# A change to a kernel

A Trainium2 kernel in Tile. Each change is traced through the code before it is run; then its result is given, and at the end why.

## The inputs

From the reference program:

~~~python
D_MODEL = 1024
BATCH = 1
SEQ = 256
DEPTH = 2
N_MIXERS = 2
N_A_LAYERS = (DEPTH + 1) // 2
N_B_LAYERS = DEPTH // 2
D_FF = ((8 * D_MODEL // 3 + 127) // 128) * 128
CHUNK = 128
A_DIM = 2 * D_MODEL
A_HEADS = 8
A_HEAD_DIM = A_DIM // A_HEADS
POOL_WINDOWS = (2, 4, 8, 16)
B_GROUPS = len(POOL_WINDOWS)
B_DIM = D_MODEL
B_GROUP_DIM = B_DIM // B_GROUPS
EPS = 1e-6
_first_inputs = first_inputs
_narrow_inputs = first_inputs
DEPTH_2 = 1
MLA_HEADS = 8
MLA_Q_RANK = 256
MLA_KV_RANK = 128
MLA_NOPE = 64
MLA_ROPE = 32
MLA_V = 64
ROPE_THETA = 10000.0
DSA_HEADS = 8
DSA_KV_HEADS = 2
DSA_HEAD_DIM = 64
IDX_HEADS = 8
IDX_DIM = 32
IDX_TOPK_MAX = 256
N_EXPERTS = 32
TOP_K = 4
D_EXPERT = D_MODEL
SWIGLU_ALPHA = 1.702
SWIGLU_LIMIT = 7.0
NORM_EPS = 1e-6
NEG_INF = -1e30
Q_BLOCK = 128
MOE_BLOCK = 128
MIX_WIDTH = MLA_HEADS * MLA_V + DSA_HEADS * DSA_HEAD_DIM
IN_WIDTH = sum(IN_SPLITS)
DEPTH_3 = 1
CHUNK_3 = 64
SB_HEAD_DIM = 64
SB_HEADS = D_MODEL // 128
SSM_WIDTH = D_MODEL // 2
def setup_inputs(seed=0):
    out = dict(first_inputs(seed))
    for name, value in second_inputs(seed + 1).items():
        if name != "x":
            out[name + "_2"] = value
    for name, value in third_inputs(seed + 2).items():
        if name != "x":
            out[name + "_3"] = value
    return out
def setup_inputs(seed=0):
    import zlib
    import numpy as np
    out = dict(_drawn_inputs(seed))
    spreads = {}
    factors = {'b_ada_2': 7.181,
     'g_pre_mix_2': 8.0,
     'g_post_mix_2': 8.0,
     'g_pre_ffn_2': 8.0,
     'g_post_ffn_2': 24.262,
     'g_q_a_2': 8.0,
     'g_kv_a_2': 8.0,
     'w_q_b_2': 4.879,
     'b_router_2': 8.0,
     'b_mlp1_2': 27.789,
     'b_mlp2_2': 64.0,
     'norm_mix_pre_3': 2.737,
     'norm_mix_post_3': 3.339,
     'b_gate_3': 26.876,
     'ssm_a_re_3': 64.0,
     'ssm_a_im_3': 44.136,
     'ssm_log_dt_3': 53.48,
     'ssm_b_re_3': 64.0,
     'ssm_b_im_3': 64.0,
     'ssm_c_re_3': 64.0,
     'ssm_c_im_3': 63.392,
     'ssm_b_glu_3': 39.221,
     'norm_xa_pre_3': 3.504,
     'norm_xa_post_3': 3.411,
     'norm_ffn_post_3': 3.904,
     'ffn_conv_b_3': 8.0}
    for name, (base, spread) in spreads.items():
        noise = np.random.default_rng([zlib.crc32(name.encode()), seed]).standard_normal(out[name].shape)
        drawn = base * np.exp(spread * noise) if base else spread * noise
        out[name] = jnp.asarray(drawn.astype(out[name].dtype))
    for name, factor in factors.items():
        out[name] = (out[name] * factor).astype(out[name].dtype)
    return out
~~~

## The kernel

This version passes the check below. Parts that the changes do not touch are left out, as marked.

~~~python
import itertools
import math
from contextlib import ExitStack, contextmanager
import numpy as np
import concourse.bass as bass
import concourse.tile as tile
from concourse import mybir
from concourse.masks import make_identity
from concourse._compat import with_exitstack
F32 = mybir.dt.float32
F32R = mybir.dt.float32r
I32 = mybir.dt.int32
# ... lines 13 to 31 left out
FILLS = (0, 4), (4, 5), (5, 7), (7, 8)
MANUAL = ("mix3", "attn", "pool", "xa")
class Net:
    def __init__(self, ctx, tc, I):
        self.ctx, self.tc, self.nc, self.I = ctx, tc, tc.nc, I
# ... lines 37 to 39 left out
        self.psum = pool("psum", 8, space=PSUM)
# ... lines 41 to 56 left out
    def rings(self, split, right=0, left=0):
# ... lines 58 to 60 left out
        if self.ring_size != split:
            if self.ring_scope is not None:
                self.ring_scope.close()
            self.ring_size = split
            self.ring_scope = ExitStack()
            if split:
                self.splitp = self.ring_scope.enter_context(self.tc.tile_pool(name=self.nm("splitp"), bufs=split, reuse_waits="tile"))
        self.turn_of = [self.splitp] * split
# ... lines 69 to 76 left out
        return self.psum.tile([P, 512], F32, tag="b", name=self.nm("b"))
# ... lines 78 to 93 left out
        at = 0
# ... lines 95 to 136 left out
    def split(self, hi, lo, src):
        a = self.nc.scalar.copy(hi, src)
        return a.ins, self.nc.vector.tensor_tensor(lo, src, hi.bitcast(F32), op=ALU.subtract).ins
    def table(self, name):
        self.tc.keep_in_program_order(self.nc.scalar.preload_act_table_set(name))
    @contextmanager
    def behind(self, instructions):
        with ExitStack() as scope:
            for x in instructions:
                scope.enter_context(self.tc.issue_after(x))
            yield
    def mm3(self, out, whi, wlo, xhi, xlo, start, stop):
        mm = self.nc.tensor.matmul
        mm(out, whi, xhi, start=start, stop=False, skip_group_check=True)
        mm(out, whi, xlo, start=False, stop=False, skip_group_check=True)
        mm(out, wlo, xhi, start=False, stop=stop, skip_group_check=True)
    def norm_begin(self):
        self.sums = self.small.tile([P, 2, T], F32, tag="sums", name=self.nm("sums"), bufs=1)
    def norm_parts(self, p, g):
        nc = self.nc
        for j in (2 * p, 2 * p + 1):
            x = self.xT[:, j, :]
            a = nc.scalar.activation(self.xhi[:, j, :], x, AF.Identity, scale=g[:, j:j + 1])
            b = nc.vector.scalar_tensor_tensor(self.xlo[:, j, :], x, g[:, j:j + 1], self.xhi[:, j, :].bitcast(F32),
                                               op0=ALU.mult, op1=ALU.subtract)
        if p == 0:
            self.begun = [a.ins, b.ins]
    def square(self, pool, p):
        nc = self.nc
        x = self.xT[:, 2 * p:2 * p + 2, :]
        if p == 0:
            nc.scalar.activation(self.sums, x, AF.Square)
            return
        sq = pool.tile([P, 2, T], F32, tag="sq", name=self.nm("sq"), bufs=2)
        nc.scalar.activation(sq, x, AF.Square)
        nc.gpsimd.tensor_tensor(self.sums, self.sums, sq, op=ALU.add)
    def add_up(self, acc, tail, update, nxt, pool, fill=()):
        nxt.begin()
        fill = list(fill)
        with self.in_order():
            for p in range(KT // 2 + nxt.lag):
                if p < KT // 2:
                    self.acc_tail(acc, tail, p)
                    update(p, self.xT[:, 2 * p:2 * p + 2, :])
                if p >= nxt.lag:
                    nxt.feed(p - nxt.lag, pool)
                    if p >= KT // 2 and fill:
                        fill.pop(0)()
    def acc_tail(self, acc, tail, p):
        done = lambda q, part, last: [self.acc_feed_n(acc, n, unit, x, False, last) for unit, x in part for n in (2 * q, 2 * q + 1)]
        if p == 0:
            done(0, tail[:-1], False)
            done(1, tail[:-1], False)
        elif p > 1:
            done(p, tail[:-1], False)
        done(p, tail[-1:], True)
# ... lines 193 to 200 stand in the diff
        ms = self.small.tile([P, 2], F32, tag="ms", name=self.nm("ms"))
        nc.vector.tensor_scalar(ms, ssq, 1.0 / n, EPS, op0=ALU.mult, op1=ALU.add)
        r2 = self.small.tile([P, 2], F32, tag="r2", name=self.nm("r2"))
        self.powered = nc.gpsimd.tensor_tensor(r2, ms, self.mhalf[:, 0:2], op=ALU.pow).ins
        return r2
    def rstd_start(self):
        ps = self.bank()
        for z in range(2):
            for h in range(2):
                self.nc.tensor.matmul(ps[:, h:h + 1], self.sums[:, z, h * P:(h + 1) * P], self.ones,
                                      start=z == 0 and h == 0, stop=z == 1, skip_group_check=True)
        return self.rstd_tok(ps[:, 0:2], D)
    def rstd_end(self, r2):
        return self.columns_out(self.small, r2, "rb")
    def rstd(self):
        r2 = self.rstd_start()
        return self.rstd_end(r2), r2
    def columns(self, r):
        ps = self.bank()[:, :T]
        for h in range(2):
            self.nc.tensor.matmul(ps[:, h * P:(h + 1) * P], r[:, h:h + 1].to_broadcast([P, P]), self.ident,
                                  start=h == 0, stop=True, skip_group_check=True)
        return ps
    def columns_out(self, pool, r, tag):
        rb = pool.tile([P, T], F32, tag=tag, name=self.nm(tag))
        self.nc.scalar.copy(rb, self.columns(r))
        return rb
    def rstd_twice(self):
        nc = self.nc
        assert D == 32 * 32
        ms = self.small.tile([P, 4], F32, tag="ms2", name=self.nm("ms2"))
        r = self.small.tile([P, 4], F32, tag="r2x2", name=self.nm("r2x2"), bufs=1)
        ssq = self.ssq[:, 0:4].rearrange("p (h z) -> p z h", h=2)
        nc.vector.tensor_scalar(ms[:, 0:2], ssq[:, 0, :], 1.0 / D, EPS, op0=ALU.mult, op1=ALU.add)
        nc.vector.scalar_tensor_tensor(ms[:, 2:4], ms[:, 0:2], D * EPS, ssq[:, 1, :], op0=ALU.mult, op1=ALU.add)
        nc.gpsimd.tensor_tensor(r, ms, self.mhalf, op=ALU.pow)
        return r[:, 0:2], r[:, 2:4]
    def slot(self, dtype=F32):
        return self.rawp.tile([P, 2048], dtype, tag="raw", name=self.nm("raw"))
    def raw(self, src, k, n, load=True):
        t = self.slot()[:, :k * n].rearrange("p (k n) -> p k n", k=k)
        if load:
            self.nc.sync.dma_start(t, src.rearrange("(k p) n -> p k n", p=P))
        return t
    def unit(self, src, slot=False):
        hi, lo = self.parts(src.shape[1], src.shape[2], slot)
        self.latest = self.split(hi, lo, src)
        return hi, lo
    def parts(self, a, b, slot=False):
        if slot:
            t = self.slot(F32R).rearrange("p (z n) -> p z n", z=2)
        else:
            self.turn_of.append(self.turn_of.pop(0))
            t = self.turn_of[-1].tile([P, 2, 1024], F32R, tag="hi", name=self.nm("hi"))
        return tuple(t[:, z, :a * b].rearrange("p (a b) -> p a b", a=a) for z in range(2))
    def ahead(self, makers, n):
        todo, done = list(makers), []
        def get():
            while todo and len(done) <= n:
                done.append(todo.pop(0)())
            return done.pop(0)
        return get
    def lin_n(self, w, tiles, xhi, xlo, evac, n=2, wave=0, begin=None, late=0, units=(), between=None):
# ... lines 264 to 269 left out
        def unit(i, m, q, bb):
            if i not in raws:
                raws[i] = self.raw(w[:, tiles[i]:tiles[i] + m * P], k, m * P)
            return self.unit(raws[i][:, :, q * P:(q + bb) * P])
# ... lines 274 to 279 left out
        get = self.ahead([lambda a=a: unit(*a) for a in steps[len(units):]], n)
        waiting = []
        if wave:
            assert all(bb == 1 for *_, bb in steps)
            units = units or [get() for _ in range(wave)]
            ps = [self.bank() for _ in range((wave + 1) // 2)]
            view = lambda i: ps[i // 2][:, i % 2 * T:i % 2 * T + T]
            for kk in range(k):
                for i, (hi, lo) in enumerate(units):
# ... lines 289 to 293 left out
        for i, m, q, bb in steps[wave:]:
            hi, lo = get()
            for z in range(bb):
# ... lines 297 to 300 left out
                waiting.append((i + q + z, ps[:, :T]))
# ... lines 302 to 320 left out
    def ffn(self, w_in, w_out, nxt, side, pieces=False, ready=(), fill=()):
# ... lines 322 to 324 left out
        with self.tc.tile_pool(name=self.nm("ffna"), bufs=3) as ap_:
# ... lines 326 to 357 left out
            def first(j, k):
                if k == 0:
                    gu[j] = self.bank()
                for i, s in enumerate("gu"):
# ... lines 362 to 365 left out
            def act(j, rb):
# ... lines 367 to 374 left out
                self.split(hi, lo, s)
# ... lines 376 to 413 left out
    def sgu(self, w_in, w_s, b_s, w_out, vg, nxt):
        nc = self.nc
        A2 = 2048
        with self.tc.tile_pool(name=self.nm("sgu1"), bufs=1) as p1, \
# ... lines 418 to 438 left out
            get = self.ahead([lambda c=c, u=u: v_unit(c, u) for c in range(4) for u in range(4)], 4)
            for c in range(4):
                pv = [self.bank(), self.bank()]
                for u in range(4):
                    hi, lo = get()
# ... lines 444 to 464 left out
            def out(i):
# ... lines 466 to 471 left out
                else:
                    tail.append((unit, pend.pop(0)))
            def evac(n, ps):
# ... lines 475 to 488 left out
                self.split(hi, lo, g)
                pend.append((hi, lo))
# ... lines 491 to 496 left out
    def pool_mixer(self, w_in, w_grp, scale, w_out, nxt):
        nc = self.nc
        Z = 16
        with self.tc.tile_pool(name=self.nm("pm1"), bufs=1) as p1, \
# ... lines 501 to 515 left out
            def out(i):
# ... lines 517 to 522 left out
                else:
                    tail.append((unit, pend.pop(0)))
            def group(i):
                g = place[2 * i] // 2
                hi, lo = self.unit(grp[:, 2 * g:2 * g + 2, :])
                for z in range(2):
# ... lines 529 to 537 left out
                    pend.append((yhi, ylo))
# ... lines 539 to 542 left out
            def evac(i, ps):
# ... lines 544 to 563 left out
                self.split(qhi[:, n, :], qlo[:, n, :], m)
                for f, *a in after.get(i, ()):
# ... lines 566 to 570 left out
    def ada_jobs(self, scratch, c, w, b, mod):
# ... lines 572 to 589 left out
        def load():
            rows = self.small.tile([48, 4, P], F32, tag="adarow", name=self.nm("adarows"), bufs=1)
            got.append(rows)
# ... lines 593 to 626 left out
    def column(self, out, values, row):
# ... lines 628 to 630 left out
        for i, x in enumerate(values):
# ... lines 632 to 644 left out
    def softmax(self, pool, ps, scale, scales=None):
# ... lines 646 to 649 left out
        at = [sum(y.shape[1] for y in ps[:i]) for i in range(c + 1)]
        p = pool.tile([P, at[-1]], F32, tag="sm_p", name=self.nm("p"))
        out = [p[:, at[i]:at[i + 1]] for i in range(c)]
        for i, x in enumerate(ps):
# ... lines 654 to 656 left out
        for i, x in enumerate(ps):
# ... lines 658 to 691 left out
    def bias_parts(self, b1):
# ... lines 693 to 696 left out
        for c in range(4):
            r = slice(32 * c, 32 * c + 32)
            self.split(parts[r, 0, :].rearrange("p (q m) -> p q m", m=4), parts[r, 1, :].rearrange("p (q m) -> p q m", m=4),
# ... lines 700 to 707 left out
        slot = self.slot()
# ... lines 709 to 722 left out
    def attn2(self, V, mod, w_in, w_q_b, w_kv_b, w_o, nxt, mem):
# ... lines 724 to 729 left out
        with self.tc.tile_pool(name=self.nm("at2"), bufs=2) as p2:
# ... lines 731 to 743 left out
            def wide(*runs):
                hi, lo = self.parts(KT, sum(m for _, m in runs))
                o = 0
                for c, m in runs:
                    self.split(hi[:, :, o:o + m], lo[:, :, o:o + m], cols(c, m))
# ... lines 749 to 759 left out
            units = [wide((0, P)), wide((P, P)), wide((256, P)), wide((384, 32), (1440, 40))]
# ... lines 761 to 769 left out
            for k in range(KT):
                for i, (hi, lo) in enumerate(units):
# ... lines 772 to 786 left out
            for i, (hi, lo) in enumerate(((cq[:, 0, 0, :], cq[:, 1, 0, :]), (cq[:, 0, 1, :], cq[:, 1, 1, :]), (ckv[:, 0, :], ckv[:, 1, :]))):
# ... lines 788 to 834 left out
            for qt in range(2):
# ... lines 836 to 838 left out
                top.append(acc)
# ... lines 840 to 861 left out
            units = [wide((416 + 64 * i, 64), (672 + 64 * i, 64)) for i in range(4)]
            qraw = self.raw(w_q_b, 2, 768).rearrange("p k (h c) -> p k h c", h=8)
            def q_tile(h0, n, parts, i, of):
                hi, lo = (t[:, 2 * i:2 * i + 2, :].rearrange("p k (h c) -> p k h c", h=n) for t in of)
                o = 0
                for c, m in parts:
                    for k in range(2):
                        self.split(hi[:, k, :, o:o + m], lo[:, k, :, o:o + m], qraw[:, k, h0:h0 + n, c:c + m])
# ... lines 870 to 883 left out
            for z in range(2):
                hi, lo = (t[:, z] for t in of)
                self.split(hi.rearrange("p (h c) -> p h c", h=8), lo.rearrange("p (h c) -> p h c", h=8), kvraw[:, :, z, :])
# ... lines 887 to 928 left out
            def values(i):
                po = self.bank()
                for z, pT in enumerate(turned.pop(i)):
                    vv = [vm[:, kt, 64 * (2 * i + z):64 * (2 * i + z) + 64] if i < 4 else vd[:, kt, 64 * z:64 * z + 64] for kt in range(2)]
                    self.attn_sum(pT, vv, po[64 * z:64 * z + 64, :T])
                self.split(self.xhi[:, i, :], self.xlo[:, i, :], po[:, :T])
# ... lines 935 to 945 left out
            last = lambda i: nc.scalar.copy(qd[:, i, :], product(units[i]))
# ... lines 947 to 966 left out
            def out(i):
# ... lines 968 to 977 left out
                else:
                    tail.append((unit, x))
# ... lines 980 to 985 left out
            for i in range(2, KT):
                out(i)
        with self.tc.tile_pool(name=self.nm("at4"), bufs=2) as p4, self.tc.tile_pool(name=self.nm("at3"), bufs=2) as p3:
            fill = (), (), ()
            if mem:
                mem.new = lambda: p4.tile([P, 2, T], F32, tag="mk", name=self.nm("mk"), bufs=1)
                mem.split(4)
                mem.split(5)
                fill = [lambda: mem.key(4, 0, 4)], [lambda: mem.key(4, 4)], [lambda: mem.key(5)]
            self.post_norm(p3, acc, tail, V["g_post_mix"], col(2), nxt, fill)
            if mem:
                mem.key(6)
        outer.close()
    def post_norm(self, pool, acc, tail, g, gate=None, nxt=None, fills=((), (), ()), room=None):
        nc = self.nc
        gg = g
        if gate is not None:
            gg = pool.tile([P, KT], F32, tag="gg", name=self.nm("gg"))
            nc.vector.tensor_tensor(gg, g, gate, op=ALU.mult)
        ssq = self.bank()[:, 0:2]
        flat = lambda t: t.rearrange("p z t -> p (z t)")
        room = pool.tile([P, KT, T], F32, tag="pn", name=self.nm("pn"), bufs=1) if room is None else room
        part = [room[:, 2 * p:2 * p + 2, :] for p in range(KT // 2)]
        jobs = [list(x) for x in fills]
        done, self.begun = [], []
        def fill(i):
            for job in jobs[i]:
                job()
        def square(p, t):
            return nc.scalar.activation(flat(t), acc[p], AF.Square).ins
        def add(t, first, last):
            q = flat(t)
            for h in range(4):
                nc.tensor.matmul(ssq[:, h % 2:h % 2 + 1], q[:, h * P:(h + 1) * P], self.ones,
                                 start=first and h == 0, stop=last, skip_group_check=True)
        def scale(p):
            for z in range(2):
                n = 2 * p + z
                nc.scalar.activation(part[p][:, z, :], self.acc_view(acc, n), AF.Identity, scale=gg[:, n:n + 1])
        if tail:
            sums = pool.tile([P, 2, T], F32, tag="sq", name=self.nm("sq"), bufs=2)
            for p in range(KT // 2):
                self.acc_tail(acc, tail, p)
                last = square(p, part[p] if p else sums)
                if p in (1, 2):
                    (nc.gpsimd if p == 1 else nc.vector).tensor_tensor(sums, sums, part[p], op=ALU.add)
            add(sums, True, False)
            fill(0)
            add(part[3], False, True)
            with self.behind([last]):
                for p in range(KT // 2):
                    scale(p)
# ... lines 1038 to 1046 stand in the diff
            for p in range(KT // 2):
                scale(p)
        r2 = self.rstd_tok(ssq, D)
        fill(1)
        rb = self.columns(r2)
        fill(2)
        if nxt is not None:
            nxt.begin()
        for p in range(KT // 2):
            for z in [slice(0, 1), slice(1, 2)] if p == 0 else [slice(0, 2)]:
                x, y = self.xT[:, 2 * p:2 * p + 2, :][:, z, :], part[p][:, z, :]
                with self.behind(done):
                    self.normed = nc.vector.tensor_tensor(y, y, rb.unsqueeze(1).to_broadcast([P, z.stop - z.start, T]), op=ALU.mult).ins
                late = p % 2 and (p == 1 or nxt is not None)
                i = (nc.gpsimd if late else nc.vector).tensor_tensor(x, x, y, op=ALU.add)
                if not late:
                    done = [i.ins]
            if nxt is not None:
                nxt.parts(p, pool)
                if p == 0 and self.begun:
                    done = self.begun[1:]
        for p in range(KT // 2 if nxt is not None else 0):
            nxt.square(p, pool)
    def moe(self, V, mod, router, w1, w2, b2, nxt, ahead, mem):
        nc, tc = self.nc, self.tc
        mm = nc.tensor.matmul
        E, S, FULL, G = 32, 64, 2, 4
        HALF = 13
        col = lambda i: mod[:, 8 * i:8 * i + 8]
        outer_pools, first_pools, first_products = ExitStack(), ExitStack(), ExitStack()
        pool = lambda name, bufs=1, **side: outer_pools.enter_context(self.tc.tile_pool(name=self.nm(name), bufs=bufs, reuse_waits="tile", **side))
        top, p0, p6 = (pool(name, side="right") for name in ("mot", "mo0", "mo6"))
        p3, pb = pool("mo3", 4), pool("mob")
        own = lambda: p3.tile([P, 2048], F32, tag="wb", name=self.nm("wb"))
        places = itertools.cycle([self.slot] * 7 + [own] * 4 + [self.slot] * 3)
        place = lambda: next(places)()
        def load(src, n, t):
            t = t.rearrange("p (k n) -> p k n", n=n)
            nc.sync.dma_start(t, src)
            return t
        chosen_rows = lambda: px.tile([P, KT, T], F32, tag="xe", name=self.nm("xe")).rearrange("p k n -> p (k n)")
        def weights(a, b, other={}, late=False):
            a = a.rearrange("(p k) n -> p k n", k=KT)
            b = b.rearrange("(p k) n -> p k n", k=KT)
            if late:
                room = [self.slot() for _ in range(4)]
                return lambda u: load(a[:, u:u + 1, :], 2048, room[u % 4]), lambda u: load(b[:, 2 * u:2 * u + 2, :], D, room[u])
            wa = {u: load(a[:, u:u + 1, :], 2048, place()) for u in range(KT) if u not in other}
            wb = [load(b[:, 2 * u:2 * u + 2, :], D, place()) for u in range(4)]
            wa.update((u, load(a[:, u:u + 1, :], 2048, t())) for u, t in other.items())
            return wa, wb
        with self.tc.high_priority():
            before = top.tile([P, P], F32, name=self.nm("before"))
# ... lines 1100 to 1116 left out
        half = [r >= HALF or (c > 0 and ranks[c - 1] == r) for c, r in enumerate(ranks)]
# ... lines 1118 to 1121 left out
        if mem:
            p5 = first_pools.enter_context(tc.tile_pool(name=self.nm("mo5"), bufs=1, reuse_waits="tile"))
            p5.tile([P, 2944], F32, name=self.nm("space"))
            with self.tc.high_priority(), self.behind([self.normed]):
# ... lines 1126 to 1131 left out
        with self.tc.high_priority():
# ... lines 1133 to 1135 left out
            with self.behind(early):
                nc.vector.tensor_reduce(ssq, router.ssq, axis=mybir.AxisListType.X, op=ALU.add)
            r2 = self.rstd_tok(ssq, D)
            with self.behind([self.powered]):
# ... lines 1140 to 1176 left out
            for h in range(2):
# ... lines 1178 to 1180 left out
                nms.append(nm_)
# ... lines 1182 to 1186 left out
                last = nc.vector.tensor_scalar(mask[:, h, :], rep[:, :E], -2e38, None, op0=ALU.is_le).ins
        if mem:
            with self.behind([self.powered]):
# ... lines 1190 to 1192 left out
        for h, s, src in turned:
            nc.scalar.activation(thi[:, h, :, s], src, AF.Identity, scale=r2[:, h:h + 1])
        def lows(some, last):
            with self.behind(last):
                for h, s, src in some:
                    x = nc.vector.scalar_tensor_tensor(tlo[:, h, :, s], src, r2[:, h:h + 1], thi[:, h, :, s].bitcast(F32), op0=ALU.mult, op1=ALU.subtract)
            return [x.ins]
# ... lines 1200 to 1209 left out
        fills = [lambda a=a, b=b: mem.key(7, a, b) for a, b in FILLS] if mem else []
        fill = lambda: fills.pop(0)() if fills else None
# ... lines 1212 to 1215 left out
        with self.behind(last):
# ... lines 1217 to 1221 left out
        last = nc.vector.tensor_scalar(perm, crow, rank[:, 1:2], None, op0=ALU.is_equal).ins
# ... lines 1223 to 1226 left out
        slot = p0.tile([P, 2, E], F32, name=self.nm("slot"))
        oh0 = pb.tile([P, 2, S], F32R, name=self.nm("oh0"))
        with self.behind([last]):
            nc.vector.scalar_tensor_tensor(slot, pp[:, :2 * E].rearrange("p (h e) -> p h e", h=2), 1.0, mask, op0=ALU.add, op1=ALU.mult)
            for h in range(2):
                last = nc.vector.tensor_scalar(oh0[:, h, :], iot, 1.0, slot[:, h, 0:1], op0=ALU.add, op1=ALU.is_equal).ins
        last = lows(turned[3:], [last])
        with self.behind(last):
# ... lines 1235 to 1237 left out
        for h, nm_ in enumerate(nms):
            with self.behind(last):
# ... lines 1240 to 1250 left out
        for some in range(0, KT, 4):
            ps = [self.bank()[:, :2 * S].rearrange("p (k n) -> p k n", k=2) for _ in range(2)]
            for i, t in enumerate((thi, tlo)):
# ... lines 1254 to 1263 left out
        with self.tc.tile_pool(name=self.nm("mo1"), bufs=1, reuse_waits="tile") as p1, \
                self.tc.tile_pool(name=self.nm("mo2"), bufs=2, reuse_waits="tile") as p2:
            def dispatch(oh, n):
                xe = chosen_rows().rearrange("p (k n) -> p k n", k=KT)[:, :, :n]
                for k in range(0, KT, 2):
                    ps = self.bank()
                    for z in range(2):
                        o = ps[:, z * n:(z + 1) * n]
                        for i, (t, h) in enumerate(((thi, 0), (thi, 1), (tlo, 0), (tlo, 1))):
# ... lines 1273 to 1305 left out
            def inner(xe, who, wa, hooks={}, also=None):
# ... lines 1307 to 1314 left out
                for j, (k, q) in enumerate(steps):
# ... lines 1316 to 1460 left out
            def beyond():
                room = p1.tile([E, 4], F32, name=self.nm("room"))
                for i, (bound, op, n) in enumerate(((FULL, ALU.is_lt, S // 2), (HALF, ALU.is_ge, -S // 2), (E - 1, ALU.is_ge, S // 2))):
                    nc.vector.tensor_scalar(room[:, i:i + 1], rank[:, 1:2], float(bound), float(n), op0=op, op1=ALU.mult)
                nc.vector.tensor_reduce(room[:, 3:4], room[:, 0:3], axis=mybir.AxisListType.X, op=ALU.add)
                nc.vector.tensor_scalar(dia, self.ident[:E, :E], room[:, 3:4], None, op0=ALU.mult)
                ps2 = self.bank()
                mm(ps2[:, :E], allone[:E, :], dia, start=True, stop=True, skip_group_check=True)
                base = p1.tile([P, E], F32, name=self.nm("base"))
                nc.vector.tensor_scalar(base, ps2[:, :E], float(S), None, op0=ALU.add)
                more = p1.tile([P, E], F32, name=self.nm("more"))
                t = p1.tile([P, E], F32, name=self.nm("t"))
                nc.vector.tensor_tensor(more, cnt, base, op=ALU.is_gt)
                for i in range(1, 4):
                    nc.vector.scalar_tensor_tensor(t, base, float(S * i), cnt, op0=ALU.add, op1=ALU.is_lt)
                    nc.vector.tensor_tensor(more, more, t, op=ALU.add)
                ends = p1.tile([P, E], F32, name=self.nm("ends"))
                nc.vector.tensor_tensor_scan(ends, allone[:, :E], more, 0.0, op0=ALU.mult, op1=ALU.add)
                nc.vector.tensor_tensor(t, ends, more, op=ALU.subtract)
                nc.vector.tensor_scalar(t, t, float(S), 1.0, op0=ALU.mult, op1=ALU.add)
                nc.vector.tensor_tensor(t, t, base, op=ALU.subtract)
                key = p1.tile([P, 2, E], F32, name=self.nm("key"))
                for h in range(2):
                    nc.vector.tensor_tensor(key[:, h, :], slot[:, h, :], base, op=ALU.is_ge)
                    u = p2.tile([P, E], F32, tag="u", name=self.nm("u"))
                    nc.vector.tensor_tensor(u, slot[:, h, :], t, op=ALU.add)
                    nc.vector.tensor_tensor(key[:, h, :], key[:, h, :], u, op=ALU.mult)
                rest = p1.tile([1, 1], I32, name=self.nm("rest"))
                nc.vector.tensor_copy(rest, ends[0:1, E - 1:E])
                at = p1.tile([P, 2], F32, name=self.nm("at"))
                nc.vector.memset(at, 0.0)
                eid = p1.tile([1, 1], I32, name=self.nm("eid"))
                ps2 = self.bank()
                mm(ps2[:, 0:1], four.rearrange("e a c -> e (a c)"), ecol, start=True, stop=True, skip_group_check=True)
                ecol4 = p1.tile([P, 1], F32, name=self.nm("ecol4"))
                nc.vector.tensor_copy(ecol4, ps2[:, 0:1])
                return ends, key, rest, at, eid, ecol4
            c = 0
            for turn_, r in enumerate(order):
                e = nc.sync.value_load(ids[0:1, c:c + 1], min_val=0, max_val=E - 1)
                wa, wb = weights(w1[bass.ds(e, 1)].rearrange("o a n -> (o a) n"), w2[bass.ds(e, 1)].rearrange("o a n -> (o a) n"))
                mine = [c, c + 1] if r < FULL else [c]
                c += len(mine)
                late = [n for n in range(3) if mem and turn_ == VALUES + 2 * n]
                for n in late:
                    mem.fetch("v", n)
                acts = first(mine, wa)
                if c < N and c not in got:
                    prepare(c)
                second(mine, [(turned_half if half[i] else turned)(a) for i, a in zip(mine, acts)], wb)
                if turn_ == VALUES - 3:
                    bias()
                    ends, key, rest, at, eid, ecol4 = beyond()
                for n in late:
                    mem.value(n, lambda: p2.tile([P, 2, T], F32, tag="a", name=self.nm("mv")))
# ... lines 1516 to 1521 stand in the diff
                u = p2.tile([P, E], F32, tag="u", name=self.nm("u"))
                nc.vector.tensor_scalar(u, ends, at[:, 0:1], None, op0=ALU.is_le)
                nc.vector.tensor_reduce(who[:, 0:1], u, axis=mybir.AxisListType.X, op=ALU.add)
                nc.vector.tensor_copy(eid, who[0:1, 0:1])
                e = nc.sync.value_load(eid[0:1, 0:1], min_val=0, max_val=E - 1)
                wa, wb = weights(w1[bass.ds(e, 1)].rearrange("o a n -> (o a) n"), w2[bass.ds(e, 1)].rearrange("o a n -> (o a) n"), late=True)
                sel = p2.tile([P, 1], F32, tag="chosen", name=self.nm("chosen"))
                nc.vector.tensor_tensor(sel, ecol4, who[:, 0:1], op=ALU.is_equal)
                oh = p2.tile([P, 2, S], F32R, tag="oh1", name=self.nm("oh1"))
                gcol = p2.tile([P, 4], F32, tag="gcol", name=self.nm("gcol"))
                for h in range(2):
                    u = p2.tile([P, E], F32, tag="u", name=self.nm("u"))
                    v = p2.tile([P, E], F32, tag="v", name=self.nm("v"))
                    nc.vector.tensor_scalar(u, key[:, h, :], at[:, 1:2], None, op0=ALU.subtract)
                    nc.vector.tensor_scalar(v, u, 1.0, None, op0=ALU.is_ge)
                    nc.vector.scalar_tensor_tensor(v, u, float(S), v, op0=ALU.is_le, op1=ALU.mult)
                    nc.vector.tensor_tensor(u, u, v, op=ALU.mult)
                    nc.vector.tensor_reduce(gcol[:, 2 + h:3 + h], u, axis=mybir.AxisListType.X, op=ALU.add)
                    nc.vector.tensor_tensor(u, gate[:, h, :], v, op=ALU.mult)
                    nc.vector.tensor_reduce(gcol[:, h:h + 1], u, axis=mybir.AxisListType.X, op=ALU.add)
                    nc.vector.tensor_scalar(u[:, 0:1], gcol[:, 2 + h:3 + h], 1.0, None, op0=ALU.subtract)
                    nc.vector.tensor_scalar(oh[:, h, :], iot, u[:, 0:1], None, op0=ALU.is_equal)
                xe = dispatch(oh, S)
                ohT = back(([oh[:, h:h + 1, :].bitcast(F32) for h in range(2)], [gcol[:, h:h + 1] for h in range(2)]))
                y = rows()
                rows_out(*outer([(turned(inner(lambda k: xe[:, k, :], sel, wa)), False)], wb), y, 0)
                close(y, ohT, 1, False, True)
                nc.vector.tensor_scalar(at[:, 0:1], at[:, 0:1], 1.0, None, op0=ALU.add)
                nc.vector.tensor_scalar(at[:, 1:2], at[:, 1:2], float(S), None, op0=ALU.add)
# ... lines 1551 to 1560 stand in the diff
        t = pool.tile(shape, F32, name=self.nm("index"))
        self.nc.gpsimd.iota(t, pattern=pattern, base=base, channel_multiplier=ch, allow_small_or_imprecise_dtypes=True)
        return t
    def exp_parts(self, pool, x, shape):
        nc = self.nc
        new = lambda nme: pool.tile(shape, F32, name=self.nm(nme))
        xc, n, f, p = new("xc"), new("xn"), new("xf"), new("xp")
        nc.vector.tensor_scalar(xc, x, -87.0, 88.0, op0=ALU.max, op1=ALU.min)
        magic = 12582912.0
        nc.vector.tensor_scalar(n, xc, 1.0 / math.log(2.0), magic, op0=ALU.mult, op1=ALU.add)
        nc.vector.tensor_scalar(n, n, magic, None, op0=ALU.subtract)
        nc.vector.scalar_tensor_tensor(f, n, -LN2_A, xc, op0=ALU.mult, op1=ALU.add)
        nc.vector.scalar_tensor_tensor(f, n, -LN2_B, f, op0=ALU.mult, op1=ALU.add)
        terms = [1.0 / math.factorial(i) for i in range(9, 0, -1)]
        nc.vector.tensor_scalar(p, f, terms[0], terms[1], op0=ALU.mult, op1=ALU.add)
        for c in terms[2:]:
            nc.vector.tensor_tensor(p, p, f, op=ALU.mult)
            nc.vector.tensor_scalar(p, p, c, None, op0=ALU.add)
        nc.vector.tensor_tensor(p, p, f, op=ALU.mult)
        ni = pool.tile(shape, I32, name=self.nm("ni"))
        nc.vector.tensor_scalar(n, n, 127.0, 8388608.0, op0=ALU.add, op1=ALU.mult)
        nc.vector.tensor_copy(ni, n)
        return ni.bitcast(F32), p
    def ssm_jobs(self, scratch, a_re, a_im, log_dt, b_re, b_im, c_re, c_im):
        nc = self.nc
        R = 16
        tt = nc.vector.tensor_tensor
        rot = self.const.tile([P, 2, 8, R], F32, name=self.nm("rot"))
        fac = self.const.tile([P, 2, R], F32, name=self.nm("fac"))
        self.decay = self.const.tile([P, R], F32, name=self.nm("decay"))
        self.tab = scratch.tile([P, 2048], F32, name=self.nm("tab"))
        self.turns = scratch.tile([4, P, 4, 2, T], F32, name=self.nm("turns"))
        S = {}
        def load():
            slot = self.slot()
            at = 0
            def take(n):
                nonlocal at
                at += n
                return slot[:, at - n:at]
            S["tab"] = self.slot()
            S["rows"] = rows = take(P)[0:48, :]
            S["ldt"] = ldt = take(2)[0:48, :]
            S["b"] = [take(256).rearrange("p (r c) -> p r c", r=R) for _ in range(2)]
            S["uw"] = [take(256).rearrange("p (r c) -> p r c", r=R) for _ in range(2)]
            S["blk"] = take(512).rearrange("p (r a c) -> p r a c", r=R, a=2)
            S["c"] = take(256).rearrange("p (i n) -> p i n", i=4)
            nc.gpsimd.dma_start(rows[0:16, :], a_re.rearrange("(r a) p -> r (a p)", a=2))
            nc.gpsimd.dma_start(rows[16:32, :], a_im.rearrange("(r a) p -> r (a p)", a=2))
            nc.gpsimd.dma_start(ldt[32:48, :], log_dt.rearrange("(r a) -> r a", a=2))
            for t, src in zip(S["b"], (b_re, b_im)):
                nc.gpsimd.dma_start(t, src.rearrange("(r a) p c -> (a p) r c", a=2))
# ... lines 1613 to 1761 left out
    def mix3(self, V, w_in, w_glu, w_a, w_s, w_out, nxt, units, ahead):
# ... lines 1763 to 1766 left out
        with self.tc.tile_pool(name=self.nm("mx1"), bufs=1, reuse_waits="tile") as p1, \
# ... lines 1768 to 1772 left out
            with self.tc.tile_pool(name=self.nm("mx2"), bufs=1, reuse_waits="tile") as q1, \
                    self.tc.tile_pool(name=self.nm("mx3"), bufs=2, reuse_waits="tile") as q2:
# ... lines 1775 to 1783 left out
                def turn(i):
                    t = self.slot().rearrange("p (b z t) -> p b z t", b=4, z=2)
                    nc.sync.dma_start(t, self.turns[i])
                    turns.append(t)
# ... lines 1788 to 1791 left out
                for i in range(2):
                    for z, n in enumerate("qk"):
# ... lines 1794 to 1811 left out
                W = T + P
# ... lines 1813 to 1826 left out
                def value(z):
                    if z == 0:
                        pend["pv"] = [self.bank(), self.bank()]
                    pv = pend["pv"]
                    hi, lo = self.unit(raws["v", z // 2][:, z % 2 * 2:z % 2 * 2 + 2, :])
                    for h in range(2):
                        for y in range(2):
                            kk = 2 * z + y
                            s = slice(h * P, (h + 1) * P)
                            self.mm3(pv[h], self.xhi[:, kk, s], self.xlo[:, kk, s], hi[:, y, :], lo[:, y, :], kk == 0, kk == KT - 1)
                    if z == 3:
                        for h in range(2):
                            nc.scalar.activation(v[:, h, :], pv[h], AF.Identity, scale=r2[:, h:h + 1])
                self.lin_n(w_in, [1536 + P * i for i in range(4)], xhi, xlo, evac_u, wave=4, begin=begin_u, units=units, between=lambda: value(0))
                value(1)
                def begin(i):
                    zs, es = [], []
                    for z in range(2):
# ... lines 1845 to 1848 left out
                        zs.append(zt)
                        es.append(q2.tile([P, W], F32, tag="sbe", name=self.nm("sbe"), bufs=4))
# ... lines 1851 to 1873 left out
                def attend(i):
# ... lines 1875 to 1881 left out
                    self.split(ao[:, 0, i, :], ao[:, 1, i, :], po[:, :T])
# ... lines 1883 to 1902 left out
                plan = [[], [(value, 2)], [(value, 3)], [(F, "q", 0)], [(F, "k", 0)], [(F, "q", 1), (B_, 0)], [(F, "k", 1)],
# ... lines 1904 to 1906 left out
                for n in range(16):
# ... lines 1908 to 1910 left out
                    late.append(self.scan_step(q2, tab, turns, u, yv, n // 4, n % 4))
# ... lines 1912 to 1925 left out
                with self.tc.issue_after(pend["exp"].ins):
                    for i in range(4):
                        last = nc.scalar.activation(u[:, i, :], u[:, i, :], AF.Gelu_apprx_tanh)
                for i in range(4):
                    self.split(ys[0][:, i, :], ys[1][:, i, :], u[:, i, :])
                gates(1, (1,), False)
                with self.tc.issue_after(last.ins):
# ... lines 1933 to 1935 left out
                for i0 in (0, 2):
                    hi, lo = self.unit(raws["glu"][:, :, i0 * P:(i0 + 2) * P])
                    for i in (i0, i0 + 1):
# ... lines 1939 to 1945 left out
                        self.split(so[:, 0, i, :], so[:, 1, i, :], t)
            with self.tc.tile_pool(name=self.nm("mx5"), bufs=2) as p2:
# ... lines 1948 to 1961 left out
                def merge(n):
# ... lines 1963 to 1966 left out
                    self.merged = self.split(hi, lo, a)
                    merged[n] = hi, lo
                def out(n):
# ... lines 1970 to 1977 left out
                    else:
                        tail.append((unit, merged.pop(n)))
# ... lines 1980 to 1988 left out
                units = self.first_units(*ahead.pop(0))
                def early():
                    with self.behind(self.merged):
                        ahead.append(units())
                self.post_norm(p2, acc, tail, V["norm_mix_post"], None, nxt, ((), (), [early]))
    def cross(self, V, wq, wo, nxt, units, ahead):
        nc = self.nc
        mm = nc.tensor.matmul
        with self.tc.tile_pool(name=self.nm("xa1"), bufs=1, side="right", reuse_waits="tile") as p1, \
                self.tc.tile_pool(name=self.nm("xa2"), bufs=2) as p2:
# ... lines 1999 to 2016 left out
            def values(h):
# ... lines 2018 to 2021 left out
                for d in range(2):
                    hi = p2.tile([P, T], F32R, tag="yhi", name=self.nm("yhi"), bufs=4)
                    lo = p2.tile([P, T], F32R, tag="ylo", name=self.nm("ylo"), bufs=4)
                    self.split(hi, lo, po[:, d * T:(d + 1) * T])
                    outs[2 * h + d] = hi, lo
            def out(i):
# ... lines 2028 to 2034 left out
                else:
                    tail.append((unit, outs.pop(i)))
# ... lines 2037 to 2042 left out
            def evac(i, ps):
                nc.vector.tensor_tensor(q[:, i, :], ps, rb, op=ALU.mult)
                for f, a in after.get(i, ()):
                    f(a)
            self.lin_n(wq, [P * i for i in range(8)], lambda k: self.xhi[:, k, :], lambda k: self.xlo[:, k, :], evac, wave=4, begin=begin, late=4, units=units)
            if ahead:
                self.turn_of = [self.splitp] * 4
                ahead.append(self.first_units(*ahead.pop(0))())
            self.post_norm(p2, acc, tail, V["norm_xa_post"], None, nxt, room=self.slot().rearrange("p (k t) -> p k t", k=KT))
            self.rings(4)
    def conv_ffn(self, V, w_up, w_down, nxt, units):
# ... lines 2054 to 2058 left out
        with self.tc.tile_pool(name=self.nm("cv"), bufs=3) as ap_:
            raw, W, WO, gu, A = {}, {}, {}, {}, {}
            for i, unit in enumerate(units):
                W["gu"[i // 2], i % 2] = unit
            if units:
# ... lines 2064 to 2071 left out
            def ordered(src):
                nonlocal last
                with self.behind(last):
                    unit = self.unit(src)
# ... lines 2076 to 2087 left out
            def first(j, k):
                if k == 0:
                    gu[j] = self.bank()
                for i, s in enumerate("gu"):
# ... lines 2092 to 2094 left out
            def act(j, rb):
                ps = gu.pop(j)
                o = []
                for i in range(2):
# ... lines 2099 to 2107 left out
                    o.append(c)
# ... lines 2109 to 2112 left out
                self.split(hi, lo, o[0])
# ... lines 2114 to 2141 left out
class Memory:
    def __init__(self, net, scratch, mem, g, wk, wv):
        self.net, self.mem, self.g, self.wk, self.wv = net, mem, g, wk, wv
        net.mk = scratch.tile([P, KT, T], F32, name=net.nm("mk"))
        net.mv = scratch.tile([P, 2, D], F32, name=net.nm("mv"))
        self.raws, self.units, self.late, self.m2f = {}, {}, None, []
# ... lines 2148 to 2177 left out
    def split(self, i):
        if i not in self.units:
            self.units[i] = self.net.unit(self.fetch("k", i // 2)[:, :, i % 2 * P:(i % 2 + 1) * P])
        return self.units[i]
    def key(self, i, a=0, b=KT):
# ... lines 2183 to 2186 left out
        hi, lo = self.split(i)
# ... lines 2188 to 2194 left out
    def last_split(self, pool):
        new = pool.tile([P, 2, T], F32, name=self.net.nm("mk"))
        t = pool.tile([P, 2, 1024], F32R, name=self.net.nm("mu"))
        self.units[7] = tuple(t[:, z, :].rearrange("p (a b) -> p a b", a=KT) for z in range(2))
        hi, lo = self.units[7]
        src = self.fetch("k", 3)[:, :, P:2 * P]
        self.net.nc.vector.tensor_copy(hi, src)
        self.new = lambda: new
        return self.net.nc.vector.tensor_tensor(lo, src, hi.bitcast(F32), op=ALU.subtract).ins
    def whole(self, pool, i):
        t = pool.tile([P, 4, T], F32, name=self.net.nm("m2f"))
        self.m2f.append(t)
        self.net.nc.gpsimd.tensor_tensor(t, *(t.bitcast(F32)[:, 4 * i:4 * i + 4, :] for t in self.m2), op=ALU.add)
    def value(self, i, new=None, a=0, b=2 * KT):
        net = self.net
        w = self.fetch("v", i)
        if a == 0:
            self.pv = net.bank()
        for n in range(a, b):
            h, k = n // KT, n % KT
            net.nc.tensor.matmul(self.pv[:, h * T:(h + 1) * T], self.m2f[k // 4][:, k % 4, h * P:(h + 1) * P], w[:, k, :], start=n == 0,
                                 stop=k == KT - 1, skip_group_check=True)
        if b < 2 * KT:
            return
        out = (new or self.new)().rearrange("p h t -> p (h t)")
        net.nc.scalar.copy(out, self.pv)
        net.nc.gpsimd.dma_start(net.mv[:, :, 256 * i:256 * i + 256], out.rearrange("p (h t) -> p h t", h=2))
class Norm:
# ... lines 2223 to 2229 left out
    def square(self, p, pool):
        self.net.square(pool, p)
    def feed(self, p, pool):
        self.parts(p, pool)
        self.square(p, pool)
class Twice(Norm):
# ... lines 2236 to 2243 left out
    def feed(self, p, pool):
        net = self.net
        sq = pool.tile([P, 2, T], F32, tag="sq", name=net.nm("sq"), bufs=2)
        net.nc.scalar.activation(sq, net.xT[:, 2 * p:2 * p + 2, :], AF.Square)
        for z in range(2):
            for h in range(2):
                net.nc.tensor.matmul(net.ssq[:, 2 * h:2 * h + 2], sq[:, z, h * P:(h + 1) * P], self.w[:, 2 * p + z, :],
                                     start=p == 0 and z == 0 and h == 0, stop=p == KT // 2 - 1 and z == 1, skip_group_check=True)
class Router(Norm):
# ... lines 2253 to 2259 left out
    def parts(self, p, pool):
        net, nc = self.net, self.net.nc
        self.turned.append(net.bank())
# ... lines 2263 to 2268 left out
    def square(self, p, pool):
        net, nc = self.net, self.net.nc
        sq = pool.tile([P, 2, T], F32, tag="sq", name=net.nm("sq"), bufs=2)
        for h in range(2):
            nc.scalar.activation(sq[:, h, :], self.turned[p][:, h * T:(h + 1) * T], AF.Square, accum_out=self.ssq[:, h, p:p + 1])
class Nothing(Norm):
    def __init__(self):
        pass
    def begin(self):
        pass
    def parts(self, p, pool):
        pass
    square = parts
def model(ctx, tc, I, out, stages=None):
    net = Net(ctx, tc, I)
    nc = net.nc
    on = lambda s: stages is None or s in stages
# ... lines 2286 to 2309 left out
    def vectors():
        V.update(net.load_vecs(groups, nc.sync))
        V["mix3"], V["xa"], V["conv"] = (V.get(k) for k in ("norm_mix_pre", "norm_xa_pre", "norm_ffn_pre"))
# ... lines 2313 to 2330 left out
    def feed(s):
        n = norm_of(s)
        n.begin()
        with tc.tile_pool(name="first", bufs=2) as pool:
            if type(n) is Norm:
# ... lines 2336 to 2338 left out
                for p in range(KT // 2):
                    n.square(p, pool)
# ... lines 2341 to 2346 left out
    ssm, mem = [lambda: None] * 15, None
# ... lines 2348 to 2350 left out
        mem = Memory(net, scratch, I["mem_3"][0], lambda: V["norm_mem"], I["xa_wk_3"][0], I["xa_wv_3"][0])
# ... lines 2352 to 2360 left out
    if not has("f00"):
        with tc.tile_pool(name="turn", bufs=2) as net.turnp:
# ... lines 2363 to 2366 left out
            if mem:
                mem.new = lambda: net.turnp.tile([P, 2, T], F32, tag="mem", name=net.nm("mem"))
# ... lines 2369 to 2374 left out
                for i in range(4):
                    mem.value(i)
                mem = None
    ahead = []
    for i, s in enumerate(todo):
        after = todo[i + 1] if i + 1 < len(todo) else None
        nxt = norm_of(after)
        units, ahead = (ahead[0] if ahead else ()), []
        if after == "mix3":
            ahead.append((I["w_in_3"][0], [1536 + P * z for z in range(4)]))
        if after == "xa":
            ahead.append((I["xa_wq_3"][0], [P * z for z in range(4)]))
        if after == "conv" and s == "xa":
            ahead.append((I["ffn_w_up_3"][0], [0, P, D_FF, D_FF + P], 1))
        size = {"moe": (0,), "mix3": (4,), "xa": (4,), "conv": (4, 4), "attn": (4, 0, 4)}.get(s, (8,))
# ... lines 2390 to 2393 left out
        if s in ("f00", "f01", "f10", "f11"):
# ... lines 2395 to 2397 left out
            if s == "f11" and mem:
                mem.new = lambda: net.turnp.tile([P, 2, 2, T], F32, tag="both", name=net.nm("mk"))[:, 0]
                ready = [lambda i=i: mem.split(i) for i in range(2)]
# ... lines 2401 to 2406 left out
        elif s == "moe":
            k = lambda n: I[n + "_2"][0]
            net.moe(V, mod, route, k("w_mlp1"), k("w_mlp2"), k("b_mlp2"), nxt, ahead, mem)
        elif s == "mix3":
            k = lambda n: I[n + "_3"][0]
            net.mix3(V, k("w_in"), k("ssm_w_glu"), k("w_branch_attn"), k("w_branch_ssm"), k("w_out"), nxt, units, ahead)
        elif s == "xa":
            k = lambda n: I[n + "_3"][0]
            net.cross(V, k("xa_wq"), k("xa_wo"), nxt, units, ahead)
        elif s == "conv":
            net.conv_ffn(V, I["ffn_w_up_3"][0], I["ffn_w_down_3"][0], nxt, units)
# ... lines 2418 to 2453 left out
~~~

## The check

Each version is built for the chip and then run in the instruction-level simulator with its race detector on. The run must end, and the outputs must be finite and agree with the reference within bounds. A version can fail by a data race, a semaphore race, a deadlock, NaN or inf, wrong values, a read of memory that it has not written, or a refusal by the build. The simulator fills memory that was never written with NaN and refuses most reads of bytes that still belong to an earlier tile. Tile gives a tile its slot at its first write; tiles of one tag take their slots in the order in which the code first writes them, while other ready work may be reordered; a deadlock over slots is found when the kernel is built. The race detector takes semaphore waits and drains, with what follows from them, as order. Queue order serves between TensorE's matmuls and transposes, except in the row-tile case below; on another engine it does not order a compute instruction's write after an earlier compute instruction's read, whatever the distance. It also counts as data races, when nothing orders them, two engines on one PSUM bank and 32-partition quadrant, reads included; two matmuls from different row tiles of one tiling mode into one bank and quadrant; and two Pool instructions in which different Q7 cores both read or both write the same 16 partitions, the cores being counted from each operand's start partition. A wait on an engine's compute instruction covers its earlier compute instructions. Most reads of SBUF or PSUM bytes last written under another tensor's name are refused, padding included.

## Change 1, to the kernel above

~~~diff
--- before.py
+++ after.py
@@ -193,8 +193,8 @@
     def first_units(self, w, tiles, n=0):
         raws = [self.raw(w[:, c:c + 2 * P], KT, 2 * P) for c in tiles[::2]]
         src = [r[:, :, z * P:(z + 1) * P] for r in raws for z in range(2)]
-        def get():
-            return [self.unit(x, i >= len(src) - n) for i, x in enumerate(src)]
+        def get(a=0, b=len(src)):
+            return [self.unit(x, i >= len(src) - n) for i, x in enumerate(src) if a <= i < b]
         return get
     def rstd_tok(self, ssq, n):
         nc = self.nc
@@ -1038,9 +1038,9 @@
         else:
             sq = [pool.tile([P, 2, T], F32, tag="sq4", name=self.nm("sq4"), bufs=4) for _ in range(KT // 2)]
             for p in range(KT // 2):
-                square(p, sq[p])
+                a = square(p, sq[p])
                 if p:
-                    nc.vector.tensor_tensor(sq[0], sq[0], sq[p], op=ALU.add)
+                    self.summed = a, nc.vector.tensor_tensor(sq[0], sq[0], sq[p], op=ALU.add).ins
             fill(0)
             done = self.latest[1:]
             add(sq[0], True, True)
@@ -1516,6 +1516,7 @@
             units = self.first_units(*ahead.pop(0)) if ahead else None
             if mem:
                 mem.fetch("v", 3)
+                pass
             count = nc.values_load(rest[0:1, 0:1], min_val=0, max_val=E)
             with tc.For_i(0, count, 1):
                 who = p2.tile([P, 2], F32, tag="who", name=self.nm("who"))
@@ -1551,10 +1552,15 @@
         outer_pools.close()
         self.rings(4)
         with self.tc.tile_pool(name=self.nm("mo4"), bufs=2) as p4, self.in_order():
-            fills = [lambda: ahead.append(units())] if units else [], [], []
+            fills = [], [], []
+            if units:
+                def split():
+                    with self.behind(self.summed):
+                        ahead.append(units())
+                fills[0].append(split)
             if mem:
                 mv = p4.tile([P, 2, T], F32, name=self.nm("mv"), bufs=1)
-                for i, a, b in ((0, 0, 8), (1, 8, 12), (2, 12, 16)):
+                for i, a, b in ((0, 0, 4), (1, 4, 8), (2, 8, 16)):
                     fills[i].append(lambda a=a, b=b: mem.value(3, lambda: mv, a, b))
             self.post_norm(p4, acc, [], V["g_post_ffn"], col(5), nxt, fills)
     def index(self, pool, shape, pattern, base, ch):
~~~

### Trace

1. The hunks in order.
   - `first_units`: `get` gains parameters `a=0, b=len(src)` and a filter `if a <= i < b`. It touches the raw slots and the `splitp` tiles.
   - `post_norm`, branch without a tail: the result of `square` is kept in `a`, and for p of 1 to 3 `self.summed` becomes a pair of `a` and the vector add's `.ins`. No buffer changes.
   - `moe`: a `pass` after `mem.fetch("v", 3)`.
   - End of `moe`: `fills[0]` gets `split`, which runs `units()` inside `self.behind(self.summed)`. The ranges of `mem.value(3, ...)` go from (0,8), (8,12), (12,16) to (0,4), (4,8), (8,16).

2. `first_units`. The default `b=len(src)` is evaluated when `def get` runs, after `src` is built. With two raws, `src` has 4 entries, so `b` is 4. Every caller printed uses `units()` or `first_units(...)()`, so `a=0, b=4`.
   The index `i` still counts from `enumerate(src)`, so `i >= len(src) - n` is unchanged. For conv, `tiles` is `[0, P, D_FF, D_FF + P]` with n = 1; `tiles[::2]` gives two raws and again 4 sources. The name `b` shadows nothing used inside. All four units are made in the same order as before.

3. `self.summed`. Does `square` return an instruction or a wrapper? It is `return nc.scalar.activation(...).ins`, so `a` is an instruction. The second member is `nc.vector.tensor_tensor(...).ins`. By Python precedence, `self.summed = a, X.ins` is a tuple of two.
   At p = 0 nothing is stored; at p = 3 the pair is (fourth square on ScalarE, third add on VectorE). `behind` iterates and calls `self.tc.issue_after(x)` for each, the same form as `self.behind(self.merged)`, where `merged` is the pair `a.ins, ...ins` from `split`. The types match.

4. Is `summed` set before `split` reads it? `moe` passes `acc, []`, so `if tail` is false and the `else` branch runs. The loop sets `self.summed` at p = 1, 2 and 3, then `fill(0)` runs `split`, which looks up `self.summed` at call time. So the attribute exists and holds the pair from this call.

5. Can the new edges close a cycle? `issue_after(ins)` adds a NoSync edge to `ins` from each instruction traced on that engine. The traced work in `units()` is four `split` calls: `scalar.copy` to hi and `vector.tensor_tensor` to lo.
   The edges put the four copies behind the fourth square on ScalarE, and the four subtracts behind the third add on VectorE. The squares read `acc[p]` and write `sq4`; the adds read `sq4`. Neither needs a unit.
   The code is inside `self.in_order()`, whose body is left out; if it keeps program order, the edges point the same way, since squares and adds come first in the code. All edges run from earlier to later code, so no cycle forms.

6. Slots for the units. `self.rings(4)` gives `splitp` 4 bufs, and `parts` takes `self.turn_of[-1].tile([P, 2, 1024], F32R, tag="hi")` four times. Four tiles in four slots, as before; no fifth is taken between. Their readers are in `mix3`, through `units`.
   Could a slot wait on something behind the fill? `rings` closes or reuses the pool before; the four tiles are the first in it after `moe`, where size is `(0,)`, so no old tile of this pool remains. No wait comes from this ring.

7. `done = self.latest[1:]` after `fill(0)`. `latest` is set by `unit` to the pair from `split`. In the fills, `split` runs first, then `mem.value`, which calls no `unit`. So `latest[1:]` is the last subtract on VectorE, as when the lambda called `units()`. It is later passed to `behind(done)` around the first VectorE multiply of `y`: later code behind earlier code. Consistent.

8. `fills` structure. `fills = [], [], []` is a tuple of lists; `fills[0].append(split)` mutates the first. Without `units` it stays empty, matching `fills[i].append` for `mem`. In `post_norm`, `jobs = [list(x) for x in fills]`. `split` takes no arguments and `job()` passes none. `units` and `ahead` are closure reads. Nothing rebinds `ahead` in the printed lines, and `ahead.append` mutates the caller's list.

9. `mem.value(3, ..., a, b)` by hand. First call a = 0, b = 4: `self.pv = net.bank()`, n = 0..3, h = 0, k = 0..3, `start` only at n = 0; `b < 16` returns.
   Second, 4..8: h = 0, k = 4..7, `stop` at n = 7. `self.m2f[1]` covers k // 4 = 1.
   Third, 8..16: h = 1, k = 0..7, `stop` at n = 15; then `b == 16`, so copy and DMA. Sixteen matmuls each once, in the same order as 0-8, 8-12, 12-16.
   One `start` clears the bank's bits; columns T..2T find them clear at n = 8 and overwrite, which is the Trainium skill's PSUM page rule that a matmul without `first_mm` overwrites where the bit is clear.

10. Does the value group's bank meet others? Between pieces, `add(sq[0], True, True)` writes `ssq`, taken by `self.bank()` earlier, and `self.columns(r2)` takes another bank. `pv` is live from fill 0 until the copy in fill 2. Previously it was live over the same span, since the first piece was in fill 0 and the copy in fill 2. Bank count and the order of the `self.bank()` calls are unchanged: acc, ssq, pv, columns.
    The `rb` bank is read by the VectorE multiplies after fill 2; the `pv` copy on ScalarE reads another bank, so no collision by bank.

11. Does w stay valid? `w = self.fetch("v", i)` is called in each piece with i = 3. The fetch body is left out; the first fetch is at `mem.fetch("v", 3)` before the loop, and a repeated call was made in three pieces before too. The number of calls is the same. `mv` has `bufs=1` and is first written by the copy in fill 2, as before.

12. Order on ScalarE around the last piece. In fill 2 the `mv` copy needs n = 15, eight matmuls instead of four after `columns`. It waits on TensorE, which waits on nothing later. `nxt.begin()` and `nxt.parts` follow; the ScalarE activations of `nxt.parts` need `xT` updates and come after. No backward dependence arises.

13. The `pass` has no effect. Other callers of the no-tail branch, if any, only set `self.summed`. In the tail branch nothing reads it, and `early` in `mix3` uses `self.merged`.

14. Weighing. Semaphores come from the framework and the new edges are NoSync ordering that agrees with data and program order. The riskiest new item is `behind(self.summed)` around the units; it closes on `self.summed = a, ...` preceding `fill(0)` in the branch that `[]` selects. The regrouped value matmuls keep order, start and stop. The forecast is that the version passes.

Verdict before the run: it passes the check (chance of passing: 95 in 100).

### Result

The version passed the check. It also gave the right result on a Trainium2 chip.

## Why change 1 passed

A near version deadlocked:

~~~text
DeadlockException: Deadlock detected!
Tile b_2578_18617 (needed by I-18560, BassTileLoopBlock from kernel.py::1521) is waiting for a slot of tag 'b' of pool 'psum' (bufs=8); only 5 of that tag's slots are held (by b_1713_14132, b_1714_14133, b_1715_14134, b_1716_14135, b_2563_18542), but this control-flow block can't start until as many are free as its body uses.
If the tiles on a line above must be live at the same time, raise bufs= for their tag or give some of them another tag.
  line 2456, in kernel: with tile.TileContext(nc) as tc:
~~~

From that version to this one:

~~~diff
--- before.py
+++ after.py
@@ -1517,5 +1517,5 @@
             if mem:
                 mem.fetch("v", 3)
-                mem.value(3, None, 0, 3)
+                pass
             count = nc.values_load(rest[0:1, 0:1], min_val=0, max_val=E)
             with tc.For_i(0, count, 1):
@@ -1561,5 +1561,5 @@
             if mem:
                 mv = p4.tile([P, 2, T], F32, name=self.nm("mv"), bufs=1)
-                for i, a, b in ((0, 3, 7), (1, 7, 10), (2, 10, 16)):
+                for i, a, b in ((0, 0, 4), (1, 4, 8), (2, 8, 16)):
                     fills[i].append(lambda a=a, b=b: mem.value(3, lambda: mv, a, b))
             self.post_norm(p4, acc, [], V["g_post_ffn"], col(5), nxt, fills)
~~~

The place to break was the life of the PSUM bank that `self.pv = net.bank()` takes when `a == 0`. `moe` runs `tc.For_i(0, count, 1)` while `acc` still holds banks, and the pool `psum` has 8.

The message gives what decided here: as it puts it, this control-flow block can't start until as many slots are free as its body uses. In the near version `mem.value(3, None, 0, 3)` stood before the loop, and its later pieces (3, 7), (7, 10), (10, 16) stood after it. Its bank therefore stayed live across the loop. The message lists five held: four with consecutive names, likely the `acc` banks, and `b_2563_18542`, likely `pv`. Three were free, and the body needs more.

In this version `pass` stands there, and the piece with `a == 0` is `(0, 0, 4)`, run by `fill(0)` inside `post_norm`, after the loop. If the other four holders are the same, four banks are free at the loop, and the passing build shows that this suffices. The bank then lives from fill 0 to the copy in fill 2, as it did before the change.

The new edges stay sound: `self.summed = a, ...` is set before `fill(0)`, and both of its instructions precede the splits in code order.

The trace in hindsight. The forecast was right; step 10 came nearest to the deciding fact, placing `pv` from fill 0 to the copy in fill 2. It did not set that bank against the slots the `For_i` body needs, and step 13 closes the `pass` line without asking what stands across the loop. The recount agrees: 4, 4 and 8 matmuls make 16, and the last piece grew from 4 to 8. Step 5 rested partly on the unseen `in_order`, steps 7 and 11 on the unseen `fetch`, and step 6 partly on unprinted lines of `rings`. The result settles those doubts for this version.

To carry over. When a change splits or moves a PSUM accumulation near a `For_i` block, check whether its bank is taken before the loop and released after it, and count the slots left for the loop body against `bufs`.
